# A change to a kernel

A Trainium2 kernel in raw Bass. Each change is traced through the code before it is run; then its result is given, and at the end why.

## The inputs

From the reference program:

~~~python
D_MODEL = 1024
BATCH = 1
SEQ = 512
DEPTH = 1
DEC_BATCH = 8
DEC_SEQ = 8
PAST_LEN = 2048
PAGE_SIZE = 128
SSM_WIDTH = D_MODEL // 2
SSM_GROUP = 16
SSM_GROUPS = SSM_WIDTH // SSM_GROUP
SSM_STATE = 64
DT_MIN = 0.001
DT_MAX = 0.1
SWA_HEADS = 8
SWA_KV_HEADS = 2
SWA_REP = SWA_HEADS // SWA_KV_HEADS
SWA_HEAD_DIM = 64
SWA_WIDTH = SWA_HEADS * SWA_HEAD_DIM
SWA_KV_WIDTH = SWA_KV_HEADS * SWA_HEAD_DIM
WINDOW = 128
REL_BUCKETS = 32
REL_MAX_DIST = 128
MEM_TOKENS = 256
MEM_HEADS = 4
MEM_HEAD_DIM = 128
MEM_WIDTH = MEM_HEADS * MEM_HEAD_DIM
N_BRANCHES = 3
IN_SPLITS = (SSM_WIDTH, SWA_WIDTH, SWA_KV_WIDTH, SWA_KV_WIDTH, MEM_WIDTH)
IN_COLS = sum(IN_SPLITS) + N_BRANCHES * D_MODEL
N_EXPERT_GROUPS = 4
EXPERTS_PER_GROUP = 8
N_EXPERTS = N_EXPERT_GROUPS * EXPERTS_PER_GROUP
TOP_K_IN_GROUP = 2
D_EXPERT = D_MODEL // 4
EPS = 1e-6
NEG_INF = -1e30
kernel_name = 'hybrid_s5_swa_sink_memx_hmoe_step'
~~~

The reference program's inputs, by name, type and shape:

~~~text
x_prompt: float32 [1, 512, 1024]
x_sample: float32 [8, 8, 1024]
cache_swa_k: float32 [1, 8, 128, 2, 64]
cache_swa_v: float32 [1, 8, 128, 2, 64]
state_ssm_re: float32 [1, 8, 32, 64]
state_ssm_im: float32 [1, 8, 32, 64]
cache_mem_k: float32 [1, 8, 256, 4, 128]
cache_mem_v: float32 [1, 8, 256, 4, 128]
mem_prompt: float32 [1, 256, 1024]
norm1_g: float32 [1, 1024]
w_in: float32 [1, 1024, 4864]
lam_re: float32 [1, 32, 64]
lam_im: float32 [1, 32, 64]
log_dt: float32 [1, 32]
bm_re: float32 [1, 32, 64, 16]
bm_im: float32 [1, 32, 64, 16]
cm_re: float32 [1, 32, 16, 64]
cm_im: float32 [1, 32, 16, 64]
d_skip: float32 [1, 512]
w_glu: float32 [1, 512, 512]
b_glu: float32 [1, 512]
sinks: float32 [1, 8]
rel_table: float32 [32, 8]
mem_norm_g: float32 [1, 1024]
w_mem_kv: float32 [1, 1024, 1024]
w_br_ssm: float32 [1, 512, 1024]
w_br_swa: float32 [1, 512, 1024]
w_br_mem: float32 [1, 512, 1024]
w_out: float32 [1, 1024, 1024]
norm2_g: float32 [1, 1024]
w_rg: float32 [1, 1024, 4]
b_rg: float32 [1, 4]
w_rexp: float32 [1, 1024, 32]
b_rexp: float32 [1, 32]
w_e_gate: float32 [1, 32, 1024, 256]
w_e_up: float32 [1, 32, 1024, 256]
w_e_down: float32 [1, 32, 256, 1024]
final_norm_g: float32 [1024]
~~~

## The kernel

This version passes the check below. Parts that the changes do not touch are left out, as marked.

~~~python
from contextlib import ExitStack
import concourse.bass as bass
from concourse import mybir
F32 = mybir.dt.float32
F32R = mybir.dt.float32r
U32 = mybir.dt.uint32
I32 = mybir.dt.int32
ALU = mybir.AluOpType
ACT = mybir.ActivationFunctionType
AX = mybir.AxisListType.X
P = 128
D = 1024
# ... lines 13 to 15 left out
TT = 5
ROWS = [128, 128, 128, 128, 64]
WROWS, WTOK = [64, 128, 128, 128, 128], [512, 0, 128, 256, 384]
# ... lines 19 to 26 left out
NE, DE = 32, 256
# ... lines 28 to 30 left out
BLK = NE + OVER
NPAIR, NPAIR_ALL = NE // 2, BLK // 2
# ... lines 33 to 39 left out
O_W = 0
# ... lines 41 to 45 left out
H_AT = [O_H + (t + 1) % TT * D for t in range(TT)]
# ... lines 47 to 50 left out
O_RS, O_EPS, O_KTS = 30784, 30800, 30816
O_ID = 31328
# ... lines 53 to 55 left out
O_A = 34336
# ... lines 57 to 80 left out
A_WG = [O_W + 2048, O_W + 4096, O_A + 4096, O_A + 6144, O_A + 10240]
# ... lines 82 to 114 left out
M_XG, M_XGT = O_X + 2048, 26624
M_THE, M_HID, M_HT, M_YO = 29952, 30816, 31072, O_TH
M_IDX = 30208
M_JUNK = O_A + 14400
M_GF = M_XG
# ... lines 120 to 129 left out
def piece_of(n, i):
    for off, dims, first, many in SLOTS_E[n % NSLOT]:
        if first <= 512 * i < first + many:
            if dims[-1][1] < 512:
                return off, dims
            rest = 512 * i - first
            jump = rest // dims[-1][1]
            return off + (jump * dims[0][0] if jump else 0) + rest % dims[-1][1], ((1, 512),)
# ... lines 138 to 140 left out
def plan_chunks():
    chunks = []
    for first, end in ((0, NPAIR), (NPAIR, NPAIR_ALL)):
# ... lines 144 to 151 left out
CHUNK_AT = {name: n for n, name in enumerate(CHUNKS)}
N_MAIN = 6 * NPAIR
# ... lines 154 to 166 left out
assert R_SIDE + 512 <= O_A
R_NB, R_RA, R_OB, R_FL, R_OV = _take(96), _take(10), _take(10), _take(10), _take(10)
R_W0, R_W1, R_SS = _take(TT), _take(TT), _take(16)
R_RH = _take(256)
_at[0] = O_H7
# ... lines 172 to 179 stand in the diff
assert 10 * OVER <= 40 * TT
assert _at[0] <= O_H and R_MK + 64 * TT <= O_RS
def plan_jobs():
    jobs = [f"u{t}" for t in range(TT - 1)] + ["rsb", "u4"] + [f"kv{t}" for t in range(TT)]
# ... lines 184 to 205 left out
    return {j: i for i, j in enumerate(jobs)}
# ... lines 207 to 226 left out
def block_index(block):
    if block[0] == "w":
        return NBLOCKS - 4 + block[1]
    return NBLOCKS - 4 - len(BRANCH_BLOCKS) + BRANCH_BLOCKS.index(block)
# ... lines 231 to 243 left out
SAMPLE = [n for n, unit in enumerate(UNITS) if unit[0] in ("ws", "ms")]
SWA = [n for n, unit in enumerate(UNITS) if unit[0] in ("w", "ws")]
J = plan_jobs()
def build(nc, small, ssm, h0, xT, x, memT, mem, wstream, wexp, bias, sbias, skT, sv, mkT, mv, cache_k, cache_v,
# ... lines 248 to 253 left out
    def regions(name, dtype):
        tensors = []
        with ExitStack() as stack:
            for i, (start, end) in enumerate(REGIONS):
# ... lines 258 to 260 left out
    with ExitStack() as ctx:
        def sem(name):
            return ctx.enter_context(nc.semaphore(name))
        ps = [ctx.enter_context(nc.psum_tensor(f"ps{i}", [P, 1024], F32)) for i in range(4)]
        def view(tensors, off, dims, p0=0, pn=P):
            i = next(i for i, (_, end) in enumerate(REGIONS) if off < end) if isinstance(off, int) else 3
# ... lines 267 to 270 left out
        def at(off, *dims, p0=0, pn=P):
            return view(sb, off, dims, p0, pn)
        def r32(off, n):
            return view(sr, off, ((1, n),))
        def pat(i, off, *dims, p0=0, pn=P):
            return bass.AP(ps[i], p0 * 1024 + off, [[1024, pn]] + [[s, n] for s, n in dims])
        ident = at(O_ID, (1, 128))
# ... lines 278 to 282 left out
        ld = {n: sem("ld_" + n) for n in ("small", "ssm", "const", "h0", "memT", "mem", "bias", "samp", "svn", "uc", "T",
                                          "rows", "wr", "gf")}
        ld_x4 = sem("ld_x4")
        ld_xT = [sem(f"ld_xT{i}") for i in range(5)]
        ld_row = [sem(f"ld_row{t}") for t in range(TT)]
        squares, consts_set, gx_ready, xn_ready = sem("squares"), sem("consts_set"), sem("gx_ready"), sem("xn_ready")
# ... lines 289 to 315 left out
        y_sent = [sem(f"y_sent{i}") for i in range(2)]
        xt_ps, xT_sb, gu_ps, th_ready, hid_ready, hT_ps, hT_sb, y_ps, y_copied = (
            sem(n) for n in ("xt_ps", "xT_sb", "gu_ps", "th_ready", "hid_ready", "hT_ps", "hT_sb", "y_ps", "y_copied"))
        rootf, y_sum, y_done, y_st = (sem(n) for n in ("rootf", "y_sum", "y_done", "y_st"))
# ... lines 320 to 327 stand in the diff
            return J[job] % 4
        def filled(eng, job):
            eng.wait_ge(ps_ready, J[job] + 1)
        def free_count(job):
# ... lines 332 to 343 left out
            def do(self, ins, to=None, value=None):
                to = self.step if to is None else to
                ins.then_inc(to, 1)
                self.count[id(to)] = self.count.get(id(to), 0) + 1
                self.last = (to, self.count[id(to)] if value is None else value)
# ... lines 349 to 353 left out
        def _(sp):
# ... lines 355 to 362 left out
            for t in range(TT):
                R = ROWS[t]
                sp.dma_start(at(A_XR[t], (1, D), pn=R), x[t * 128:t * 128 + R, :]).then_inc(ld_row[t], 16)
            sp.dma_start(at(A_XR[4], (1, D), p0=64, pn=64), x[512:576, :]).then_inc(ld_row[4], 16)
# ... lines 367 to 415 left out
            sp.wait_ge(x2_out[1], 32)
            for n in range(19, N_MAIN):
                wait_pos(sp, ew_used, n + 1 - NSLOT)
                chunk(n, 2 * CHUNKS[n][1] + CHUNKS[n][3])
# ... lines 420 to 436 stand in the diff
                sp.wait_ge(added, 1)
                for n in range(N_MAIN, len(CHUNKS)):
                    j = 2 * (CHUNKS[n][1] - NPAIR) + CHUNKS[n][3]
                    e = sp.value_load(at(M_IDX + 64 + j, (1, 1), pn=1).bitcast(I32), min_val=0, max_val=NE - 1)
                    sp.wait_ge(ew_used, n + 1 - NSLOT)
                    chunk(n, e)
                sp.wait_ge(xt_ps, NPAIR_ALL)
                load_gain()
                for s in range(2):
# ... lines 446 to 454 stand in the diff
        def _(pe):
            blocks_taken = [0]
            def take(job):
                if J[job] >= 4:
# ... lines 459 to 470 left out
            def mm(*a, **kw):
                return signed(nc.tensor.matmul(*a, **kw))
            def three(out, w_hi, w_lo, x_hi, x_lo, start, stop, n=TH, steps=None):
                hi, lo = ((n, 1), (n, 1)) if steps is None else ((s, 2) for s in steps)
                x_hi, x_lo = view(sr, x_hi, (hi, (1, n))), view(sr, x_lo, (lo, (1, n)))
                mm(out, r32(w_hi, 128), x_hi, start=start, stop=False)
                mm(out, r32(w_hi, 128), x_lo, start=False, stop=False)
                return mm(out, r32(w_lo, 128), x_hi, start=False, stop=stop)
# ... lines 479 to 495 left out
            def split_block(jobs, between=None):
                b = blocks_taken[0]
                w = weights()
                pe.wait_ge(lo_ready, LOWS.index(b) + 1)
                for i, job in enumerate(jobs):
# ... lines 501 to 513 left out
            def side_by_side(job, rows_at, ws):
                for kt in range(KT):
                    if job == "w00":
                        pe.wait_ge(gate_used, 9 + kt)
                    for i, (w, n) in enumerate(ws):
# ... lines 519 to 562 left out
            pe.wait_ge(lo_ready, LOWS.index(XS[-1]) + 1)
# ... lines 564 to 577 left out
            for i in range(4):
                take(f"VT{i}")
                for n in range(8):
                    last = turn_tile(pat(pair(f"VT{i}"), n * 128, (1, 128)),
                                               at(O_O + (8 * i + n) * 128, (1, 128)), ident)
# ... lines 583 to 623 left out
            for i in range(4):
                w = weights()
                take(f"mm{i}")
                pe.wait_ge(lo_ready, LOWS.index(f"mm{i}") + 1)
# ... lines 628 to 738 left out
            def rotate(n):
                pe.wait_ge(sel_ready, SAMPLE.index(n) + 1)
# ... lines 741 to 752 left out
            def piece(name):
# ... lines 754 to 759 left out
                if kind != "c":
                    pe.wait_ge(lo_ready, LOWS.index(blk) + 1)
# ... lines 762 to 772 left out
                else:
                    if name == "p0":
                        pe.wait_ge(lo_ready, LOWS.index("os") + 1)
                    if name == "p8":
                        pe.wait_ge(lo_ready, LOWS.index("om") + 1)
# ... lines 778 to 828 left out
            def ranks(t):
                R = WROWS[t]
# ... lines 831 to 837 left out
            def table(t):
                R = WROWS[t]
                pe.wait_ge(oh_ready, t + 1)
                take(f"tb{t}")
                for x in range(2):
                    for k in range(2):
                        last = mm(pat(pair(f"tb{t}"), 0, (1, 2 * NPAIR), p0=RB * x, pn=RB),
                                  at(R_RH + (t % 2) * 128 + k * RB, (1, RB), pn=R),
                                  at(R_EV + (t % 2) * 128 + k * 32 + x, (64, 2), (2, NPAIR), pn=R),
# ... lines 847 to 853 left out
            for b in range(4):
                job = f"w{b}1"
                take(job)
                pe.wait_ge(lo_ready, LOWS.index(("w", b)) + 1)
# ... lines 858 to 883 left out
            def first_rows(t):
                R = WROWS[t]
# ... lines 886 to 888 left out
                for kt in range(KT):
                    last = mm(pat(pair("xs"), kt * 128, (1, 128)), at(H_AT[t] + kt * 128, (1, 128), pn=R),
# ... lines 891 to 918 left out
            def turn_rows(i):
                pe.wait_ge(xg_ready[i % 2], 16 * ((i + 1) // 2))
                wait_pos(pe, xT_sb, i)
                for kt in range(KT):
                    last = turn_tile(pat(0, kt * 128, (1, 128)), at(M_XG + (i % 2) * 1024 + kt * 128, (1, 128)), ident)
                last.then_inc(xt_ps, 1)
# ... lines 925 to 942 left out
            def turn_hidden(i):
                pe.wait_ge(hid_ready, i + 1)
                wait_pos(pe, hT_sb, i)
                for c in range(2):
                    last = turn_tile(pat(2, c * 128, (1, 128)), at(M_HID + c * 128, (1, 128)), ident)
                last.then_inc(hT_ps, 1)
            def down(i):
# ... lines 950 to 952 left out
                for half in range(2):
# ... lines 954 to 958 left out
                    if i == NPAIR - 1 and half == 0:
# ... lines 960 to 962 left out
            def own_rows(t, start=True):
                for half in range(2):
                    mm(pat(PE_TILES[t], half * 512, (1, 512)), ident, at(H_AT[t] + half * 512, (1, 512)), start=start,
                       stop=not start)
            def slot_weights():
                pe.wait_ge(slot_oh, 1)
                for t in range(TT):
                    R = WROWS[t]
# ... lines 971 to 973 left out
            def body(i, first, last):
# ... lines 975 to 978 left out
                if last:
                    own_rows(2)
                elif not first:
                    turn_hidden(i - 1)
                if i == NPAIR - 3:
# ... lines 984 to 994 left out
            def pairs(i0, i1):
                if i0:
                    turn_rows(i0)
                for i in range(i0, i1):
# ... lines 999 to 1033 stand in the diff
            with pe.If(many > 0):
                owed[:] = left
                own_rows(2, start=False)
                pe.wait_ge(oh2_ready, 1)
                for x in range(2):
                    for n in range(10):
                        R = WROWS[n % TT]
# ... lines 1041 to 1043 left out
                pairs(NPAIR, NPAIR_ALL)
                pe.wait_ge(y_lo, 5)
                for t in range(TT):
                    pe.wait_ge(ld_row[t], 80 if t < TT - 1 else 96)
                sums()
        @block.scalar
        def _(act):
# ... lines 1051 to 1064 left out
            for t in range(TT):
                R = ROWS[t]
                act.wait_ge(ld_row[t], 16 if t < TT - 1 else 32)
                wait_pos(act, squares, t)
                fn(at(A_Y, (1, D)), at(A_XR[t], (1, D)), ACT.Square, accum_out=at(O_RS + t, (1, 1))).then_inc(squares, 1)
            act.wait_ge(squares, TT)
            fn(at(O_RS, (1, TT)), at(O_RS, (1, TT)), ACT.Sqrt, scale=1.0 / D, bias=at(O_EPS, (1, 1))).then_inc(root_ready, 1)
            def copy_out(job, dst, src, to, **kw):
                filled(act, job)
                c.free(fn(dst, src, ACT.Copy, **kw), job)
                act.wait_ge(*c.last)
                act.sem_inc(to, 1)
            def copy_sides(job, dst, n, to):
                filled(act, job)
                for i in range(2):
                    ins = fn(at(dst + i * n, (1, n), pn=64), pat(pair(job), 0, (1, n), p0=64 * i, pn=64), ACT.Copy,
                             scale=at(O_RS + 4, (1, 1), p0=64 * i, pn=64))
# ... lines 1082 to 1086 left out
            def high_x(part):
                dst, src, n = X_PARTS[part]
                fn(r32(dst, n), at(O_X + src, (1, n)), ACT.Copy).then_inc(hi_ready, 1)
            def early_high(b):
                act.wait_ge(w_ready[b % RING], 16 * loads_to(b))
                fn(r32(EARLY_HI[b], WB), at(raw_at(b), (1, WB)), ACT.Copy).then_inc(hi_ready, 1)
            act.wait_ge(rs_ready, 1)
            for t in range(TT - 1):
                R = ROWS[t]
                copy_out(f"u{t}", at(A_US + t * 512, (1, 512), pn=R), pat(pair(f"u{t}"), 0, (1, 512), pn=R), u_sb,
                         scale=at(O_RS + t, (1, 1), pn=R))
            def gate_zero(d):
                filled(act, f"g0{d}")
                c.free(fn(at(O_TH + d * T, (TH, 2), (1, TH)), pat(pair(f"g0{d}"), 0, (512, 2), (1, TH)), ACT.Tanh, scale=0.5),
# ... lines 1101 to 1105 left out
            for t in range(TT - 1):
                R = ROWS[t]
                copy_out(f"kv{t}", at(O_KV + t * 256, (1, 256), pn=R), pat(pair(f"kv{t}"), 0, (1, 256), pn=R), kv_sb,
                         scale=at(O_RS + t, (1, 1), pn=R))
# ... lines 1110 to 1121 left out
            for m in range(4):
                copy_out(f"q{m}", at(O_Q + m * T, (TH, 2), (1, TH)), pat(pair(f"q{m}"), 0, (512, 2), (1, TH)), q_sb)
                if m == 0:
                    copy_out("kT", at(O_KT, (1, T)), pat(pair("kT"), 0, (1, T)), kT_sb)
                    for side in range(2):
                        fn(at(O_KTS, (1, NP_), p0=64 * side, pn=64), at(O_KT, (1, NP_), p0=64 - 64 * side, pn=64), ACT.Copy)\
# ... lines 1128 to 1158 left out
            def early_gate(j):
                job = f"g{j}"
                filled(act, job)
                c.free(fn(at(O_UG + j * T, (TH, 2), (1, TH)), pat(pair(job), 0, (512, 2), (1, TH)), ACT.Tanh, scale=0.5), job)
            for i in range(4):
# ... lines 1164 to 1166 left out
                fn(at(A_GL + (i % 2) * 1024, (1, 1024), pn=NC), at(A_GL + (i % 2) * 1024, (1, 1024), pn=NC), ACT.Tanh,
                   scale=0.7978845608028654).then_inc(gelu_th, 1)
            def high_weights(block):
# ... lines 1170 to 1173 left out
                fn(r32(high_at(block), 2048), at(raw_at(b), (1, WB)), ACT.Copy).then_inc(hi_ready, 1)
            def high_memory(i):
                b = MEM_BLOCK + i
                act.wait_ge(w_ready[b % RING], 16 * loads_to(b))
                fn(r32(A_MMH[i], WB), at(raw_at(b), (1, WB)), ACT.Copy).then_inc(hi_ready, 1)
            early_gate(1)
            act.wait_ge(memn, 1)
            fn(r32(A_MKH, 2048), at(A_MK, (1, 2048)), ACT.Copy).then_inc(hi_ready, 1)
# ... lines 1182 to 1186 left out
            for i in range(4):
                filled(act, f"Z{i}")
                for half in range(2):
                    ins = fn(at(O_Z + i * T + half * 4, (1, 4), (L, NC)), pat(pair(f"Z{i}"), half * 512, (NC, 4), (1, NC)),
                             ACT.Copy, scale=0.5)
# ... lines 1192 to 1203 left out
            for t in range(2):
                act.wait_ge(squares, TT + t)
                fn(at(A_MKV, (1, D)), at(A_MV + t * D, (1, D)), ACT.Square, accum_out=at(O_RS + 8 + t, (1, 1))).then_inc(squares, 1)
            act.wait_ge(squares, TT + 2)
            fn(at(O_RS + 8, (1, 2)), at(O_RS + 8, (1, 2)), ACT.Sqrt, scale=1.0 / D, bias=at(O_EPS, (1, 1))).then_inc(root_ready, 1)
            act.wait_ge(rs_ready, 2)
            for i in range(4):
                filled(act, f"mm{i}")
                c.do(fn(at(A_MKV + i * 256, (1, 256)), pat(pair(f"mm{i}"), 0, (1, 256)), ACT.Copy, scale=at(O_RS + 8, (1, 1))))
                copy_out(f"mm{i}", at(A_MKV + 1024 + i * 256, (1, 256)), pat(pair(f"mm{i}"), 512, (1, 256)), mkv_sb,
                         scale=at(O_RS + 9, (1, 1)))
# ... lines 1215 to 1246 left out
            def turned(n):
# ... lines 1248 to 1255 left out
                else:
                    w = 256 if kind == "ms" else (512 if kind == "w" and a == 0 else 1024)
                    ins = fn(at(pt, (1, w)), pat(p, 0, (1, w)), ACT.Copy)
# ... lines 1259 to 1261 left out
            def output(n):
# ... lines 1263 to 1265 left out
                if kind == "w":
                    ins = fn(at(O_O + 2 * b * T + a * 128, (T, 2), (1, 128)), pat(p, 0, (128, 2), (1, 128)), ACT.Copy)
                elif kind == "m":
                    ins = fn(at(O_O + 2304 + a * 128, (T, 4), (1, 128)), pat(p, 0, (128, 4), (1, 128)), ACT.Copy)
# ... lines 1270 to 1272 left out
            def rotated(n):
# ... lines 1274 to 1279 left out
                for kv in range(2):
                    for side in range(2):
                        ins = fn(at(O_O + 2 * kv * T + 512, (NQ, NB), (T, 2), (1, NQ), p0=64 * side, pn=64),
                                 pat(pair(f"R{n}"), 8 * side, (32, NB), (16, 2), (1, NQ), p0=64 * kv, pn=64), ACT.Copy)
# ... lines 1284 to 1288 left out
            def gate_half(name):
                j, half = int(name[1:-1]), "ab".index(name[-1])
# ... lines 1291 to 1293 left out
                c.free(fn(at(gate_slot(j) + half * TH, (1, TH)), pat(pair(name), 0, (1, TH)), ACT.Tanh, scale=0.5), name)
# ... lines 1295 to 1297 left out
            def high(dst, src, n):
                fn(r32(dst, n), at(src, (1, n)), ACT.Copy).then_inc(hi_ready, 1)
            def high_sum(d):
                act.wait_ge(gate_used, 9 + d)
                for tiles in SUM_PARTS:
                    src = O_TH + d * T + WTOK[tiles[0]]
                    if len(tiles) == 1:
                        ins = fn(r32(sum_at(tiles[0], d, 1), 128), at(src, (1, 128)), ACT.Copy)
                    else:
                        first, second = (sum_at(t, d, 1) for t in tiles)
                        ins = fn(view(sr, first, ((second - first, 2), (1, 128))), at(src, (128, 2), (1, 128)), ACT.Copy)
# ... lines 1309 to 1367 left out
            def copy_x2T(t):
                R = WROWS[t]
# ... lines 1370 to 1373 left out
            def shift(b):
                filled(act, f"w{b}0")
                fn(at(R_SIDE + b * 128, (1, 256), pn=64), pat(pair(f"w{b}0"), 0, (1, 256), p0=64, pn=64), ACT.Copy)\
                    .then_inc(side_ready, 1)
            for t in range(TT):
                R = WROWS[t]
# ... lines 1380 to 1387 left out
                ss, spare = at(R_SS + t, (1, 1), pn=R), 1 if t == TT - 1 else t % 2
                if t >= 2:
                    act.wait_ge(x2_out[spare], 16 * (2 if t == TT - 1 else t // 2))
                fn(at(M_X2 + spare * 1024, (1, D), pn=R), at(H_AT[t], (1, D), pn=R), ACT.Square, accum_out=ss).then_inc(squares, 1)
                act.wait_ge(squares, TT + 3 + t)
                fn(ss, ss, ACT.Sqrt, scale=1.0 / D, bias=at(O_EPS, (1, 1), pn=R)).then_inc(rt_ready, 1)
            act.wait_ge(rs_last, 1)
            act.wait_ge(x2_gain, 1)
            last = at(M_X2, (1, D), pn=WROWS[4])
            fn(last, last, ACT.Copy, scale=at(R_SS + 4, (1, 1), pn=WROWS[4])).then_inc(x2_ready, 1)
# ... lines 1398 to 1400 left out
            def rows_turned(i):
                act.wait_ge(xt_ps, i + 1)
                wait_pos(act, gu_ps, i)
                fn(at(M_XGT, (1, 1024)), pat(0, 0, (1, 1024)), ACT.Copy).then_inc(xT_sb, 1)
            def hidden_turned(i):
                act.wait_ge(hT_ps, i + 1)
                wait_pos(act, y_ps, i)
                fn(at(M_HT, (1, 256)), pat(2, 0, (1, 256)), ACT.Copy).then_inc(hT_sb, 1)
            def gate(i):
                act.wait_ge(gu_ps, i + 1)
                wait_pos(act, hid_ready, i)
                fn(at(M_THE, (1, 256)), pat(1, (i % 2) * 512, (1, 256)), ACT.Tanh, scale=0.5)\
                    .then_inc(th_ready, 1)
            def pairs(i0, i1):
                if i0:
                    rows_turned(i0)
                for i in range(i0, i1):
                    if i > i0:
                        hidden_turned(i - 1)
                    gate(i)
                    if i < i1 - 1:
                        rows_turned(i + 1)
                hidden_turned(i1 - 1)
            pairs(0, NPAIR)
            act.wait_ge(slot_oh, 3)
            act.wait_ge(y_sent[1], 16 * (NPAIR // 2 - 1))
            for half in range(2):
                act.wait_ge(*((y_ps, NPAIR) if half else (y_half, 1)))
                fn(r32(L_HI + half * 512, 512), pat(3, half * 512, (1, 512)), ACT.Copy, scale=at(L_W, (1, 1))).then_inc(y_hi, 1)
# ... lines 1430 to 1447 stand in the diff
            v = nc.vector
            def sm(k, n=32, p0=0, pn=P):
                return at(O_SM + S_T + 32 * k, (1, n), p0=p0, pn=pn)
            def op(ins, settle=True):
                c.do(ins)
                if settle:
                    c.settle()
# ... lines 1455 to 1477 left out
            c.do(v.reciprocal(at(O_RS, (1, TT)), at(O_RS, (1, TT))), rs_ready)
# ... lines 1479 to 1511 left out
            op(v.reciprocal(sm(7), sm(7)), False)
# ... lines 1513 to 1530 left out
            def low_x(part):
                hi, src, n = X_PARTS[part]
                dve.wait_ge(hi_ready, HIGHS.index(f"x{part}") + 1)
                v.tensor_tensor(r32(O_X + src, n), at(O_X + src, (1, n)), r32(hi, n).bitcast(F32), ALU.subtract).then_inc(lo_ready, 1)
            def early_low(b):
                dve.wait_ge(hi_ready, HIGHS.index(b) + 1)
                v.tensor_tensor(r32(raw_at(b), WB), at(raw_at(b), (1, WB)), r32(EARLY_HI[b], WB).bitcast(F32),
# ... lines 1538 to 1711 left out
            def low_memory(what, src, hi):
                dve.wait_ge(hi_ready, HIGHS.index(what) + 1)
                v.tensor_tensor(r32(src, 2048), at(src, (1, 2048)), r32(hi, 2048).bitcast(F32), ALU.subtract).then_inc(lo_ready, 1)
# ... lines 1715 to 1777 left out
            def divide(n):
                kind, a, b = UNITS[n]
                if kind in ("w", "ws"):
                    dve.wait_ge(exp_ready, SWA.index(n) + 1)
# ... lines 1782 to 1831 left out
            def low(what, src, hi, n):
                k = HIGHS.index(what) + 1
                dve.wait_ge(hi_ready, k)
                v.tensor_tensor(r32(src, n), at(src, (1, n)), r32(hi, n).bitcast(F32), ALU.subtract).then_inc(lo_ready, 1)
            def low_weights(block):
                low(block, raw_at(block_index(block)), high_at(block), WB)
            def low_sum(d):
                for k, tiles in enumerate(SUM_PARTS):
                    src = O_TH + d * T + WTOK[tiles[0]]
                    dve.wait_ge(hi_ready, HIGHS.index(("m", d, k)) + 1)
# ... lines 1842 to 1900 left out
            def add_sides(b):
                job = f"w{b}0"
                h = [at(H_AT[0] + (b + i) * 256, (1, 256), pn=64) for i in range(2)]
# ... lines 1904 to 1911 left out
            def inverse_norm(t):
                ss = at(R_SS + t, (1, 1), pn=WROWS[t])
                dve.wait_ge(rt_ready, t + 1)
                c.do(v.reciprocal(ss, ss), rs_last if t == TT - 1 else None)
                c.settle()
            def norm(t):
                R = WROWS[t]
# ... lines 1919 to 1921 left out
                c.do(v.scalar_tensor_tensor(at(M_X2 + (t % 2) * 1024, (1, D), pn=R), at(H_AT[t], (1, D), pn=R),
                                            at(R_SS + t, (1, 1), pn=R), at(M_G2, (1, D), pn=R), ALU.mult, ALU.mult), x2_ready)
            def choose(t):
                R, lg, gm, ix = WROWS[t], R_LG + 40 * t, R_GM + 8 * t, R_IX + 8 * t
                em, gx, mk = R_EM + 8 * t, R_GX + t, R_MK + 32 * t
                filled(dve, f"lg{t}")
                c.free(v.scalar_tensor_tensor(at(lg, (1, 40), pn=R), pat(pair(f"lg{t}"), 0, (1, 40), pn=R),
                                              at(R_SS + t, (1, 1), pn=R), at(M_BR, (1, 40), pn=R), ALU.mult, ALU.add), f"lg{t}")
# ... lines 1930 to 1953 left out
            def place_rows(t):
                R, mk = WROWS[t], R_MK + 32 * t
# ... lines 1956 to 1962 left out
            def select_first(t):
                R, mk, sel, tmp = WROWS[t], R_MK + 32 * t, R_SEL[t], R_SIDE + 128
                c.settle()
                for k in range(2):
                    op(v.scalar_tensor_tensor(at((sel, tmp)[k], (RB, 2), (1, RB), pn=R),
                                              at(R_RH + (t % 2) * 128 + k * RB, (0, 2), (1, RB), pn=R), at(R_SS + t, (1, 1), pn=R),
# ... lines 1969 to 1971 left out
            def first_turned():
# ... lines 1973 to 1981 left out
                dve.sem_inc(xt_ps, 1)
                dve.sem_inc(xT_sb, 1)
            def add_table(t):
# ... lines 1985 to 1990 left out
                else:
                    c.free(v.scalar_tensor_tensor(at(M_IDX, (32, 2), (1, NPAIR)).bitcast(U32), pat(pair(f"tb{t}"), 0, (16, 2), (1, 16)),
# ... lines 1993 to 2053 left out
            op(v.tensor_reduce(at(R_W0, (1, n5)), at(R_GE, (4, n5), (1, 4)), AX, ALU.add), False)
            op(v.tensor_scalar(at(R_W1, (1, n5)), at(R_ED, (1, n5)), 1.0, None, ALU.add))
            op(v.tensor_tensor(at(R_W0, (1, n5)), at(R_W0, (1, n5)), at(R_W1, (1, n5)), ALU.mult))
            op(v.reciprocal(at(R_W0, (1, n5)), at(R_W0, (1, n5))))
            op(v.tensor_scalar(at(R_W0, (1, n5)), at(R_W0, (1, n5)), 0.5, None, ALU.mult))
            op(v.tensor_tensor(at(R_W1, (1, n5)), at(R_W0, (1, n5)), at(R_ED, (1, n5)), ALU.mult))
# ... lines 2060 to 2064 left out
                dve.wait_ge(t_ready, i + 1)
                wait_pos(dve, hT_ps, i)
                v.tensor_tensor(hid, th, u, ALU.mult).then_inc(hid_ready, 1)
            def result(i):
                dve.wait_ge(y_ps, i + 1)
# ... lines 2070 to 2077 stand in the diff
                mkw = L_TMP
                for k, w in enumerate((R_W0, R_W1)):
                    op(v.tensor_tensor(at(mkw + 10 * k, (2, TT), (1, 2)), at(R_MK + 32 * n5 * k + NE - 2, (32, TT), (1, 2)),
                                       at(w, (1, TT), (0, 2)), ALU.mult), k == 1)
                for t in range(TT):
                    R = WROWS[t]
                    for k, dst in enumerate((L_ONE, L_OH[t])):
# ... lines 2085 to 2089 left out
            def pick_slots():
# ... lines 2091 to 2093 left out
                op(v.tensor_copy(at(L_W + 1, (1, 1)), at(M_IDX + 32 + NPAIR - 1, (1, 1)).bitcast(U32)), False)
                op(v.tensor_scalar(at(L_TMP, (1, 10)), at(R_IOTA, (1, 10)), -float(RB), None, ALU.mult))
                op(v.tensor_scalar(at(L_TMP, (1, 10)), at(L_TMP, (1, 10)), at(L_W + 1, (1, 1)), None, ALU.add))
                dve.wait_ge(xt_ps, NPAIR)
                c.do(v.tensor_tensor(view(sr, L_SEL, ((RB, 10), (1, RB))), at(R_IOTA, (0, 10), (1, RB)),
                                     at(L_TMP, (1, 10), (0, RB)), ALU.is_equal), slot_oh, 3)
            def pairs(i0, i1):
                for i in range(i0, i1 - 1):
                    hidden(i)
                    if i > i0:
                        result(i - 1)
                    if i == NPAIR - 4:
                        weight_diagonals()
                        weigh_slots()
                    if i == NPAIR - 2:
# ... lines 2109 to 2127 stand in the diff
                dve.wait_ge(y_lo, 2)
                result(NPAIR - 1)
                ra, ob, fl, ov = (at(o, (1, 10)) for o in (R_RA, R_OB, R_FL, R_OV))
                op(v.tensor_tensor(at(R_TM, (32, 10), (1, 32)), at(R_MK, (32, 10), (1, 32)), at(ovo, (0, 10), (1, 32)), ALU.mult))
                op(v.tensor_reduce(ob, at(R_TM, (32, 10), (1, 32)), AX, ALU.add), False)
# ... lines 2133 to 2144 left out
                numbers(R_TB, NPAIR, OVER // 2)
                pairs(NPAIR, NPAIR_ALL)
                result(NPAIR_ALL - 1)
                dve.wait_ge(y_sent[1], 16 * (NPAIR_ALL // 2))
                for dst, n in ((L_HI, 1024), (L_LO, 1024), (L_SEL, 640)):
                    v.memset(r32(dst, n).bitcast(F32), 0.0).then_inc(y_lo, 1)
# ... lines 2151 to 2192 stand in the diff
            stores = [0]
            def store(dst, src):
                pool.dma_start(dst, src).then_inc(out_st, 16)
                stores[0] += 1
            pool.wait_ge(consts_set, 3)
# ... lines 2198 to 2244 left out
            for a in range(2):
                for part, src in enumerate((mkT, mv)):
                    if part or a:
                        filled(pool, f"{'S' if part else 'O'}{UNITS.index(('ms', a if part else a - 1, 0))}")
                    for b4 in range(4):
                        pool.dma_start(at(A_MK + b4 * 1024, (1, 1024)), src[4 * a + b4]).then_inc(ld_kv[b4], 16)
            for t in range(TT):
                R = WROWS[t]
                if t == TT - 2:
                    pool.wait_ge(lo_ready, LOWS.index(("m", 4, 2)) + 1)
# ... lines 2255 to 2258 left out
                if t == TT - 1:
                    pool.wait_ge(lo_ready, LOWS.index(("m", 7, 2)) + 1)
                pool.dma_start(at(H_AT[t], (1, D), pn=R), x[WTOK[t]:WTOK[t] + R, :])\
                    .then_inc(ld_kv[t] if t < TT - 1 else ld_x4, 16)
            for t in range(TT):
                R = WROWS[t]
                if t == TT - 1:
# ... lines 2266 to 2268 left out
                    nc.gpsimd.tensor_tensor(at(M_X2, (1, D), pn=R), at(H_AT[t], (1, D), pn=R), at(M_G2, (1, D), pn=R),
                                            ALU.mult).then_inc(x2_gain, 1)
                pool.wait_ge(x2_ready, t + 1)
                pool.dma_start(x2_d[WTOK[t]:WTOK[t] + R, :], at(M_X2 + (t % 2) * 1024, (1, D), pn=R)).then_inc(x2_out[t % 2], 16)
# ... lines 2273 to 2275 left out
            def gather(i):
                wait_pos(pool, xt_ps, i - 1)
# ... lines 2278 to 2289 left out
            def pairs(i0, i1):
                if i0:
                    gather(i0)
                gather(i0 + 1)
                for i in range(i0, i1):
                    if i + 2 < i1:
                        gather(i + 2)
                    if i > i0:
                        scatter(i - 1)
            pairs(0, NPAIR)
            for s in range(2):
                pool.wait_ge(y_sent[s], 16 * (NPAIR // 2 - s))
            with pool.If(overflow(pool) > 0):
                for t in range(TT):
                    pool.wait_ge(ld_row[t], 48 if t < TT - 1 else 64)
                scatter(NPAIR - 1)
                pool.wait_ge(idx_ready, 3)
                pool.wait_ge(ld["gf"], 16)
                pairs(NPAIR, NPAIR_ALL)
# ... lines 2309 to 2319 stand in the diff
    return w.reshape(-1, P, w.shape[1]).transpose(1, 0, 2).reshape(P, -1)
def kernel(**inputs):
    import numpy as np
    import concourse.bacc as bacc
# ... lines 2324 to 2344 left out
    at = np.cumsum([0, 512, 512, 256, 512])
# ... lines 2346 to 2383 left out
    pid = NOROW - cat([k * T + WTOK[t] + ar(P)[:, None] for T_ in (T, 0) for k in (0, T_ // T) for t in range(TT)], axis=1)
# ... lines 2385 to 2412 left out
~~~

## The check

Each version is built for the chip and then run in the instruction-level simulator with its race detector on. The run must end, and the outputs must be finite and agree with the reference within bounds. A version can fail by a data race, a semaphore race, a deadlock, NaN or inf, wrong values, a read of memory that it has not written, or a refusal by the build. The simulator fills memory that was never written with NaN and refuses most reads of bytes that still belong to an earlier tile.

## Change 1, to the kernel above

~~~diff
--- before.py
+++ after.py
@@ -172,8 +172,12 @@
 R_EV, R_TB = _take(256), _take(64)
 R_BV, R_CNT = R_LG, R_TM
 R_DG = R_SEL[0]
-PE_TILES = {2: 0, 3: 3, 4: 2}
-PICKED = {0: 2, 1: 1, **PE_TILES}
+PE_TILES = {2: 0, 4: 2}
+SEEDED = {1: 1, 3: 3, 0: 1}
+PICKED = {**SEEDED, **PE_TILES}
+LOADED = [1, 3, 2, 4, 0]
+SUMMED = [1, 2, 3, 4, 0]
+ORDER = [1, 3, 2, 0, 4]
 L_HI, L_LO, L_SEL, L_W = M_YO + 1024, M_XGT, M_XG + 1024, R_SS + 13
 L_ONE, L_TMP = O_TH + 2048, R_TB + 32
 L_OH = [R_SIDE + 128 * t for t in range(4)] + [R_SEL[3]]
@@ -320,8 +324,7 @@
         more_ps, diag_w = sem("more_ps"), sem("diag_w")
         cleared, slot_oh, slot_ps, y_half, y_hi, y_lo = (sem(n) for n in (
             "cleared", "slot_oh", "slot_ps", "y_half", "y_hi", "y_lo"))
-        added = sem("added")
-        inv_ready, scaled, gained = sem("inv_ready"), sem("scaled"), sem("gained")
+        added, opened, seeded = (sem(n) for n in ("added", "opened", "seeded"))
         out_st = sem("out_st")
         block = ctx.enter_context(nc.Block())
         def pair(job):
@@ -420,17 +423,17 @@
             def load_gain():
                 sp.dma_start(at(M_GF, (1, D)), bass.AP(rows.tensor, rows.offset + D, [[0, P], [1, D]])).then_inc(ld["gf"], 16)
             def load_results():
-                for t in range(TT):
+                for t in LOADED:
                     R = WROWS[t]
                     for k in range(2):
                         sp.dma_start(at(A_WG[t] + k * D, (1, D), pn=R),
                                      y_d[k * T + WTOK[t]:k * T + WTOK[t] + R, :]).then_inc(ld_row[t], 16)
-            sp.wait_ge(xt_ps, NPAIR)
-            load_gain()
             sp.wait_ge(y_sent[0], 16 * (NPAIR // 2))
             sp.wait_ge(y_sent[1], 16 * (NPAIR // 2 - 1))
             sp.wait_ge(ew_used, CHUNK_AT["d", NPAIR - 2, 0, 1] + 1)
             load_results()
+            sp.wait_ge(xt_ps, NPAIR)
+            load_gain()
             with sp.If(overflow(sp) > 0):
                 for t in range(TT):
                     sp.wait_ge(ld_row[t], 48 if t < TT - 1 else 64)
@@ -446,9 +449,9 @@
                     sp.wait_ge(y_sent[s], 16 * (NPAIR_ALL // 2))
                 sp.wait_ge(ew_used, len(CHUNKS) - 2)
                 load_results()
-            for t in range(TT):
+            for n, t in enumerate(ORDER):
                 R = WROWS[t]
-                sp.wait_ge(*((gained, t + 1) if t < 2 else (y_done, t - 1)))
+                sp.wait_ge(y_done, n + 1)
                 sp.dma_start(out_y[WTOK[t]:WTOK[t] + R, :], at(H_AT[t], (1, D), pn=R)).then_inc(y_st, 16)
             sp.wait_ge(y_st, 16 * TT)
         @block.tensor
@@ -999,35 +1002,42 @@
                     body(i, first=(i == i0), last=(i == i1 - 1))
                 down(i1 - 1)
             pairs(0, NPAIR)
-            def picked(t, half, start):
-                for k, y in enumerate((L_HI, L_LO)):
-                    last = mm(pat(PICKED[t], half * 512, (1, 512)), r32(L_SEL + WTOK[t], 128), r32(y + half * 512, 512),
-                              start=(start and k == 0), stop=(start and k == 1))
+            def picked(t):
+                for half in range(2):
+                    for k, y in enumerate((L_HI, L_LO)):
+                        last = mm(pat(PICKED[t], half * 512, (1, 512)), r32(L_SEL + WTOK[t], 128), r32(y + half * 512, 512),
+                                  start=False, stop=(t in SEEDED and k == 1))
                 return last
+            def opening(t):
+                for half in range(2):
+                    last = mm(pat(PICKED[t], half * 512, (1, 512)), r32(L_SEL + WTOK[t], 128), r32(L_HI, 512),
+                              start=True, stop=False)
+                last.then_inc(opened, 1)
+            def picked_on_seed(t):
+                pe.wait_ge(seeded, list(SEEDED).index(t) + 1)
+                picked(t).then_inc(more_ps, 1)
             def first_choice(t):
                 pe.wait_ge(ld_row[t], 48 if t < TT - 1 else 64)
                 for half in range(2):
-                    last = mm(pat(PE_TILES[t], half * 512, (1, 512)), at(R_DG + (t - 2) * 128, (1, 128)),
+                    last = mm(pat(PE_TILES[t], half * 512, (1, 512)), at(R_DG + list(PE_TILES).index(t) * 128, (1, 128)),
                               at(A_WG[t] + half * 512, (1, 512)), start=False, stop=True)
                 last.then_inc(more_ps, 1)
             def sums():
-                for half in range(2):
-                    pe.wait_ge(y_lo, half + 1)
-                    for t in range(3):
-                        last = picked(t, half, start=(t < 2))
-                        if half and t < 2:
-                            last.then_inc(more_ps, 1)
-                own_rows(3)
-                for half in range(2):
-                    picked(3, half, start=False)
+                own_rows(4)
+                pe.wait_ge(y_lo, 1)
+                opening(1)
+                pe.wait_ge(y_lo, 2)
+                opening(3)
+                picked(2)
+                picked_on_seed(1)
                 pe.wait_ge(diag_w, 1)
                 first_choice(2)
-                pe.wait_ge(y_sum, 1)
-                own_rows(4)
-                for half in range(2):
-                    picked(4, half, start=False)
-                first_choice(3)
+                picked_on_seed(3)
+                picked(4)
                 first_choice(4)
+                pe.wait_ge(y_done, 1)
+                opening(0)
+                picked_on_seed(0)
             many, left = overflow(pe), list(owed)
             with pe.If(many < 1):
                 sums()
@@ -1430,18 +1440,14 @@
             with act.If(overflow(act) > 0):
                 pairs(NPAIR, NPAIR_ALL)
             fn(at(R_SS + 15, (1, 1)), at(O_EPS, (1, 1)), ACT.Sqrt)
-            for t in range(TT):
+            for n, t in enumerate(ORDER):
                 R = WROWS[t]
                 ss = at(R_SS + 8 + t, (1, 1), pn=R)
-                act.wait_ge(y_sum, t + 1)
-                fn(at(M_JUNK, (1, D), pn=R), at(H_AT[t], (1, D), pn=R), ACT.Square, accum_out=ss).then_inc(squares, 1)
-                act.wait_ge(squares, 2 * TT + 3 + t)
+                act.wait_ge(*((more_ps, SUMMED.index(t) + 1) if t in SEEDED else (y_sum, list(PE_TILES).index(t) + 1)))
+                total = pat(PICKED[t], 0, (1, D), pn=R) if t in SEEDED else at(H_AT[t], (1, D), pn=R)
+                fn(at(M_JUNK, (1, D), pn=R), total, ACT.Square, accum_out=ss).then_inc(squares, 1)
+                act.wait_ge(squares, 2 * TT + 3 + n)
                 fn(ss, ss, ACT.Sqrt, scale=1.0 / D, bias=at(O_EPS, (1, 1), pn=R)).then_inc(rootf, 1)
-                if t == 1:
-                    for k in range(2):
-                        h = at(H_AT[k], (1, D), pn=WROWS[k])
-                        act.wait_ge(inv_ready, k + 1)
-                        fn(h, h, ACT.Copy, scale=at(R_SS + 8 + k, (1, 1), pn=WROWS[k])).then_inc(scaled, 1)
         @block.vector
         def _(dve):
             c = Chain(dve, vec_step)
@@ -2070,8 +2076,8 @@
                 wait_pos(dve, y_sent[i % 2], 16 * (i // 2))
                 v.tensor_copy(at(M_YO + (i % 2) * 1024, (1, 1024)), pat(3, 0, (1, 1024))).then_inc(y_copied, 1)
             def weight_diagonals():
-                for t in (2, 3, 4):
-                    c.do(v.tensor_scalar(at(R_DG + (t - 2) * 128, (1, 128)), ident, at(R_W0 + t, (1, 1)), None, ALU.mult))
+                for n, t in enumerate(PE_TILES):
+                    c.do(v.tensor_scalar(at(R_DG + n * 128, (1, 128)), ident, at(R_W0 + t, (1, 1)), None, ALU.mult))
                 c.settle()
                 dve.sem_inc(diag_w, 1)
             def weigh_slots():
@@ -2109,19 +2115,24 @@
                         pick_slots()
                 result(i1 - 2)
                 hidden(i1 - 1)
-            def add_results(t, landed_rows):
+            def add_first(t, rows_landed):
                 R = WROWS[t]
-                acc, second, h = (at(a, (1, D), pn=R) for a in (A_WG[t], A_WG[t] + D, H_AT[t]))
-                dve.wait_ge(ld_row[t], landed_rows)
-                op(v.scalar_tensor_tensor(acc, acc, at(R_W0 + t, (1, 1), pn=R), h, ALU.mult, ALU.add))
-                op(v.scalar_tensor_tensor(acc, second, at(R_W1 + t, (1, 1), pn=R), acc, ALU.mult, ALU.add))
-            pairs(0, NPAIR)
-            for half in range(2):
+                acc = at(A_WG[t], (1, D), pn=R)
+                dve.wait_ge(ld_row[t], rows_landed)
+                op(v.scalar_tensor_tensor(acc, acc, at(R_W0 + t, (1, 1), pn=R), at(H_AT[t], (1, D), pn=R), ALU.mult, ALU.add))
+            def seed(t):
+                R = WROWS[t]
+                dve.wait_ge(opened, list(SEEDED).index(t) + 1)
+                c.do(v.scalar_tensor_tensor(pat(PICKED[t], 0, (1, D), pn=R), at(A_WG[t] + D, (1, D), pn=R),
+                                            at(R_W1 + t, (1, 1), pn=R), at(A_WG[t], (1, D), pn=R), ALU.mult, ALU.add), seeded)
+            def low_rows(half):
                 dve.wait_ge(y_hi, half + 1)
                 v.scalar_tensor_tensor(r32(L_LO + half * 512, 512), pat(3, half * 512, (1, 512)), at(L_W, (1, 1)),
                                        r32(L_HI + half * 512, 512).bitcast(F32), ALU.mult, ALU.subtract).then_inc(y_lo, 1)
-            add_results(0, 48)
-            add_results(1, 48)
+            pairs(0, NPAIR)
+            low_rows(0)
+            add_first(1, 48)
+            low_rows(1)
             dve.sem_inc(added, 1)
             main, c = c, Chain(dve, over_step)
             with dve.If(overflow(dve) > 0):
@@ -2151,42 +2162,34 @@
                 dve.wait_ge(ld["gf"], 32)
                 for t in range(TT):
                     dve.wait_ge(ld_row[t], 80 if t < TT - 1 else 96)
-                add_results(0, 80)
-                add_results(1, 80)
+                add_first(1, 80)
             c = main
             def combine(t):
                 R = WROWS[t]
-                h = at(H_AT[t], (1, D), pn=R)
                 dve.wait_ge(ld_row[t], 48 if t < TT - 1 else 64)
-                if t not in PE_TILES:
-                    dve.wait_ge(more_ps, t + 1)
-                    c.do(v.tensor_tensor(h, pat(PICKED[t], 0, (1, D), pn=R), at(A_WG[t], (1, D), pn=R), ALU.add), y_sum)
-                    return
-                dve.wait_ge(more_ps, t + 1)
-                rest = pat(PE_TILES[t], 0, (1, D), pn=R)
-                c.do(v.scalar_tensor_tensor(h, at(A_WG[t] + D, (1, D), pn=R), at(R_W1 + t, (1, 1), pn=R), rest,
-                                            ALU.mult, ALU.add), y_sum)
+                dve.wait_ge(more_ps, SUMMED.index(t) + 1)
+                c.do(v.scalar_tensor_tensor(at(H_AT[t], (1, D), pn=R), at(A_WG[t] + D, (1, D), pn=R), at(R_W1 + t, (1, 1), pn=R),
+                                            pat(PICKED[t], 0, (1, D), pn=R), ALU.mult, ALU.add), y_sum)
             def finish(t):
                 R = WROWS[t]
-                h = at(H_AT[t], (1, D), pn=R)
-                ss = at(R_SS + 8 + t, (1, 1), pn=R)
-                dve.wait_ge(rootf, t + 1)
-                if t < 2:
-                    c.do(v.reciprocal(ss, ss), inv_ready)
-                    return
-                if t == 2:
+                h, ss = at(H_AT[t], (1, D), pn=R), at(R_SS + 8 + t, (1, 1), pn=R)
+                total = pat(PICKED[t], 0, (1, D), pn=R) if t in SEEDED else h
+                dve.wait_ge(rootf, ORDER.index(t) + 1)
+                if t == ORDER[0]:
                     dve.wait_ge(ld["gf"], 16)
                 op(v.reciprocal(ss, ss))
-                c.do(v.scalar_tensor_tensor(h, h, ss, at(M_GF, (1, D), pn=R), ALU.mult, ALU.mult), y_done)
-            combine(0)
-            combine(1)
-            finish(0)
+                c.do(v.scalar_tensor_tensor(h, total, ss, at(M_GF, (1, D), pn=R), ALU.mult, ALU.mult), y_done)
+            seed(1)
+            add_first(3, 48)
+            seed(3)
+            add_first(0, 48)
             finish(1)
+            seed(0)
             combine(2)
-            combine(3)
+            finish(3)
             finish(2)
             combine(4)
-            finish(3)
+            finish(0)
             finish(4)
         @block.gpsimd
         def _(pool):
@@ -2309,11 +2312,6 @@
                 scatter(NPAIR_ALL - 1)
                 for s in range(2):
                     pool.wait_ge(y_sent[s], 16 * (NPAIR_ALL // 2))
-            pool.wait_ge(ld["gf"], 16)
-            for t in range(2):
-                h = at(H_AT[t], (1, D), pn=WROWS[t])
-                pool.wait_ge(scaled, t + 1)
-                nc.gpsimd.tensor_tensor(h, h, at(M_GF, (1, D), pn=WROWS[t]), ALU.mult).then_inc(gained, 1)
             pool.wait_ge(out_st, 16 * stores[0])
 def columns_block(w, cols):
     w = w[:, cols]
~~~

### Trace

1. The diff, in order.
- Tables: PE_TILES {2:0, 4:2}; SEEDED {1:1, 3:3, 0:1}; LOADED, SUMMED, ORDER.
- Semaphores: `opened`, `seeded` arrive; `inv_ready`, `scaled`, `gained` leave.
- SP: load order, `load_gain` after `load_results`, output waits on `y_done`.
- PE: `picked`, `opening`, `picked_on_seed`, `first_choice`, `sums`; PSUM tiles 0 to 3, `more_ps`.
- ACT: squares in ORDER, some reading PSUM into M_JUNK; scaled copies removed.
- DVE: diagonals, `add_first`, `seed`, `low_rows`, `combine`, `finish`.
- Pool: the gain multiply and its waits removed.

2. SP. Before, `sp.wait_ge(xt_ps, NPAIR)` stood above both loads. Does `load_results` lose an order? Its targets are the A_WG areas in O_W and O_A, guarded by y_sent[0] >= 128, y_sent[1] >= 112 and the `ew_used` wait, all kept. `xt_ps` guards M_XG, and M_GF = M_XG; `load_gain` still comes after `sp.wait_ge(xt_ps, NPAIR)`. L_SEL = M_XG + 1024 begins where the 1024 gain columns end. Each ld_row still receives two increments of 16: 48, or 64 for t = 4. Closed.

3. PE count order. `sums` increments `more_ps` in `picked_on_seed(1)`, `first_choice(2)`, `picked_on_seed(3)`, `first_choice(4)`, `picked_on_seed(0)`: values 1 to 5. SUMMED = [1,2,3,4,0] gives 1, 2, 3, 4, 5 for those tiles. `opened` goes 1, 3, 0 and `seeded` goes 1, 3, 0, both equal to list(SEEDED). Each has one producing engine.

4. `own_rows(4)` now runs before any y_lo wait and writes both banks of tile 2. Is someone still reading tile 2? ACT copies `pat(2, 0, (1, 256))` to M_HT and then increments hT_sb. `down(15)` consumes M_HT; its wait is in left-out lines 950 to 952, unchanged. The slot result's PSUM place is left out, but DVE's `pick_slots` runs at i = 14, with settled ops after its reads, before `hidden(15)` sends hid_ready 16. `turn_hidden(15)` waits for that, and precedes `down(15)` and `own_rows(4)`. So a slot read in any tile is over by then. The old `y_sum` wait protected PICKED[0] = 2, which is gone.

5. `opening(1)` writes tile 1 with start=True after y_lo >= 1. Former users of tile 1 are `gate` on ACT and `hidden` on DVE. `hidden(15)` needs th_ready from `gate(15)` and precedes `low_rows(0)`, which sends y_lo 1. The operand `r32(L_HI, 512)` is the first half, written by y_hi 1. L_SEL was complete at slot_oh 3, for which ACT waited. The same first half is used for both banks, so no unwritten value enters.
`opening(3)` waits y_lo >= 2: both ACT's y_hi reads and DVE's `low_rows(1)` read of tile 3 are over.

6. Does the seed survive? The Trainium skill's PSUM page states that VectorE writes neither set nor clear the written bits, and that a matmul without the first flag adds where the bit is set. `opening` covers columns 0..511 and 512..1023 on 128 partitions, so all bits are set. `seed` then overwrites the data with A_WG + D times R_W1 plus acc. `picked` uses start=False for HI and LO, so it adds to the seed. No other start=True reaches tile 1 or 3 between. For t = 0 the seed covers 64 rows; rows 64..127 hold finite leftovers and all readers use pn=R = 64. L_SEL + 512 + 128 = 640 stays inside the selector.
For tile 1 the sum is W0·first + h, plus W1·second, plus picked rows. Old: the same terms. Values agree.

7. The unseeded tiles. t = 2: `own_rows(2)` opened tile 0 in the last body, or was reissued in overflow. `picked(2)` adds with stop=False; `first_choice(2)` adds R_DG + 0 and stops. t = 4: `own_rows(4)`, `picked(4)`, `first_choice(4)` with R_DG + 128. `weight_diagonals` enumerates (2, 4) into the same two places. `combine` adds W1·second. Tile 3 lost its diagonal, but `add_first(3)` supplies that term.

8. Second use of tile 1. `opening(0)` waits `y_done` >= 1, which is `finish(1)`. That instruction reads tile 1 and signals at its own completion. It waited rootf 1, which ACT sends after squares shows the Square read complete. Thus ACT and DVE are both off the banks before start=True. Then opened 3, `seed(0)`, seeded 3, `picked_on_seed(0)`. Order holds, with no PSUM collision.

9. Other bank overlap. `seed(1)` writes tile 1 while PE is on tiles 3 or 0. `seed(3)` waits opened 2, and PE returns to tile 3 only after seeded 2. ACT reads tile 3 after more_ps 3; later PE work is on tiles 2 and 1. `combine(2)` reads tile 0 after more_ps 2, and PE never returns there. Clean.

10. Deadlock run. DVE: low_rows(0), add_first(1) (needs ld_row[1] 48, which needs scatters through pair 14, copied in `result(i1 - 2)` earlier), low_rows(1), seed(1), add_first(3), seed(3), add_first(0), finish(1). PE gives more_ps 1 after seeded 1, ACT gives rootf 1. `seed(0)` needs opened 3; PE needs seeded 2, the loads, diag_w and y_done 1, all earlier. finish(3) needs rootf 2 from more_ps 3. finish(2) needs rootf 3, from y_sum 1 by combine(2). combine(4) needs more_ps 4. finish(0) needs rootf 4, from more_ps 5. finish(4) needs rootf 5, from y_sum 2. No cycle. y_done rises as 1, 3, 2, 0, 4 = ORDER, matching SP's `n + 1`.

11. ACT. squares expected 2·5 + 3 + n for n = 0..4 follows issue order. M_JUNK is rewritten only after the previous squares wait. Its first use now follows more_ps 1, which needs all pair matmuls and `seed(1)`, so nothing from the weight phase is live there. A_WG[4] ends at O_A + 12288, below O_A + 14400.

12. Same-engine hazards on DVE. `add_first` uses `op`, which settles before `seed` reads acc. `reciprocal` is settled before use. `seed` takes two SBUF tensors starting at partition 0 and writes fp32 to PSUM; `finish` and `combine` take one PSUM input. These obey the skill's PSUM access rules. `finish(1)` overwrites H_AT[1], whose read in `add_first(1)` was settled; H_AT[2] and H_AT[4] are overwritten after more_ps 2 and 4, when PE has read them.

13. Overflow branch. `added` follows the settled `add_first(1)`; the unsettled `low_rows(1)` touches L_HI, L_LO and tile 3, guarded by y_lo. Is its late completion a hazard for SP's chunk loads? The chunks go to weight slots, and DVE itself waits y_lo 2 before result(15). After overflow, `add_first(1, 80)` recomputes acc from reloaded rows and untouched H_AT[1]. PE waits y_lo 5, so L_HI, L_LO and L_SEL are finite zeros and the picks add zero. Pool keeps its inner wait on ld gf 16 before gathering over M_GF; DVE waits 32 for the reload.

14. Owed increments. `signed` works on matmuls and its body is left out; the first matmul in `sums` is now in `own_rows(4)`, which carries no other increment. Removed Pool and ACT waits go with their instructions; no remaining wait names `gained`, `scaled` or `inv_ready`.

15. Weighing. No certain fault was met. The riskiest access is DVE's seed in an open PSUM group followed by start=False matmuls; it is closed by `pe.wait_ge(seeded, ...)` together with the bits set by `opening`. What remains is a possible builder objection to a vector write inside an unstopped group, for which no printed line speaks. The forecast is a pass.

Verdict before the run: it passes the check (chance of passing: 87 in 100).

### Result

The version passed the check. It also gave the right result on a Trainium2 chip.

## Why change 1 passed

A near version failed with a data race:

~~~text
PsumBankConflict: PSUM bank conflict (core 0): Activation READ(ps3) and the earlier PE WRITE(ps3) both use PSUM bank 7, partitions 0-31, and nothing orders them: the earlier instruction is PE instruction #3861 and engine Activation is only synchronized with PE instructions through #3855.
Prior Instruction I-5860 :  PE Matmult out=[dt.float32@ps3_set+512:[[1024, 128], [1, 512]]] in=[dt.float32r@sr1_set+1024:[[4032, 128], [1, 512]], dt.float32r@sr0_set+11520:[[12800, 128], [1, 128]]] start_tensor_calc=True stop_tensor_calc=False tile_size=(128, 128) tile_position=(0, 0)  update:S[opened]++1
[cut]
~~~

From that version to this one:

~~~diff
--- before.py
+++ after.py
@@ -1027,6 +1027,6 @@
                 pe.wait_ge(y_lo, 1)
                 opening(1)
+                pe.wait_ge(y_lo, 2)
                 opening(3)
-                pe.wait_ge(y_lo, 2)
                 picked(2)
                 picked_on_seed(1)
~~~

The easiest place to break is tile 3. It holds the last pair's output: ACT reads it for L_HI, one `half` at a time, and DVE reads it again for L_LO in `low_rows`. `opening(3)` then overwrites both of its banks with `start=True`. `low_rows(0)` waits only for `y_hi` 1, so `y_lo` 1 says nothing of ACT's second read. `low_rows(1)` waits for `y_hi` 2 and raises `y_lo` to 2 after its own read, so `pe.wait_ge(y_lo, 2)` before `opening(3)` covers both readers.

The near version called `opening(3)` before that wait. Its message names PE's write of `ps3_set+512` with `S[opened]++1`, the second half of `opening(3)`, against an Activation read of ps3 in bank 7. That read is the `half` = 1 copy into L_HI. DVE's second read was exposed too, though the printed part of the message does not name it. The kernel before the change issued `own_rows(3)` only after its loop had waited for `y_lo` 1 and 2.

The deciding rule comes from the message and the Trainium skill's PSUM page: two engines on one bank and quadrant must be ordered. The seed itself holds by the same page: `opening` sets the written bits, DVE's write leaves them set, and after `seeded` the `start=False` matmuls add to it.

The trace in hindsight. The forecast was right. Step 5 decided it: "`opening(3)` waits y_lo >= 2: both ACT's y_hi reads and DVE's `low_rows(1)` read of tile 3 are over", exactly what the near version lacked. Steps 6, 8 and 10 close the seed, the reuse of tile 1 and the deadlock question.

Recounted: `more_ps` 1 to 5 follows tiles 1, 2, 3, 4, 0; `y_sent` 128 and 112; first `squares` wait 13; `y_lo` 5 after overflow.

Step 4 rests partly on left-out lines for `down` and the slot product, and step 14 on the left-out `signed`. The pass settles step 15's doubt about the builder and a vector write inside an open group.

To carry over. When a change makes a `start=True` matmul reuse a PSUM tile that is read out in halves, check that the semaphore value waited for covers the last half's read by every reading engine, since a matmul group touching both banks needs both reads finished.
